# A change to a kernel

A Trainium2 kernel in raw Bass. Each change is traced through the code before it is run; then its result is given, and at the end why.

## The inputs

From the reference program:

~~~python
D_MODEL = 1024
BATCH = 1
SEQ = 128
DEPTH = 2
DEC_BATCH = 1
DEC_SEQ = 256
PAST_LEN = 128
GRID_W = 64
N_HEADS = 4
DK = D_MODEL // 8
DV = D_MODEL // 4
DK_TOT = N_HEADS * DK
DV_TOT = N_HEADS * DV
GATE_RANK = 16
GATE_TAU = 16.0
CHUNK = 64
N_GLA = (DEPTH + 1) // 2
N_MLSTM = DEPTH // 2
GLA_IN = 2 * DK_TOT + 2 * DV_TOT + 2 * GATE_RANK
MLSTM_IN = 2 * DK_TOT + 2 * DV_TOT + 4 * N_HEADS
N_GROUPS = 4
EXPERTS_PER_GROUP = 8
N_EXPERTS = N_GROUPS * EXPERTS_PER_GROUP
D_EXPERT = D_MODEL // 4
TOP_K_IN_GROUP = 2
DN_ALPHA = (2.0 * DEPTH) ** 0.25
DN_BETA = (8.0 * DEPTH) ** -0.25
LN_EPS = 1e-5
kernel_name = "hybrid_gla_mlstm_hmoe_diffusion_step"
F32 = jnp.float32
~~~

The reference program's inputs, by name, type and shape:

~~~text
x_prompt: float32 [1, 128, 1024]
x_sample: float32 [1, 256, 1024]
state_gla_S: float32 [1, 1, 2, 4, 128, 256]
state_mlstm_C: float32 [1, 1, 2, 4, 128, 256]
state_mlstm_n: float32 [1, 1, 2, 4, 128]
state_mlstm_m: float32 [1, 1, 2, 4]
c: float32 [1, 1024]
c_ctx: float32 [1024]
gla_w_in: float32 [1, 1024, 3104]
gla_w_gate: float32 [1, 2, 16, 512]
gla_b_gate: float32 [1, 2, 512]
gla_norm_g: float32 [1, 1024]
gla_w_out: float32 [1, 1024, 1024]
mlstm_w_in: float32 [1, 1024, 3088]
mlstm_b_gates: float32 [1, 4, 4]
mlstm_norm_g: float32 [1, 1024]
mlstm_w_out: float32 [1, 1024, 1024]
adaln_w: float32 [2, 1024, 6144]
adaln_b: float32 [2, 6144]
ln_g: float32 [2, 2, 1024]
ln_b: float32 [2, 2, 1024]
moe_w_group: float32 [2, 1024, 4]
moe_b_group: float32 [2, 4]
moe_w_expert: float32 [2, 1024, 32]
moe_b_expert: float32 [2, 32]
moe_w_gate: float32 [2, 32, 1024, 256]
moe_w_up: float32 [2, 32, 1024, 256]
moe_w_down: float32 [2, 32, 256, 1024]
~~~

## The kernel

This version passes the check below. Parts that the changes do not touch are left out, as marked.

~~~python
from contextlib import ExitStack
import numpy as np
import concourse.bass as bass
from concourse import mybir
F32 = mybir.dt.float32
BF16 = mybir.dt.bfloat16
I32 = mybir.dt.int32
ALU = mybir.AluOpType
ACT = mybir.ActivationFunctionType
AX = mybir.AxisListType.X
P = 128
D = 1024
KD = D // P
DEPTH = 2
N_CTX, N_LAT = 128, 256
N = N_CTX + N_LAT
NT = N // P
GRID_W = 64
H = 4
DK, DV = 128, 256
MV = DV // P
# ... lines 22 to 26 left out
NE = NGRP * EPG
DE = 256
# ... lines 29 to 31 left out
CAP = 64
NS = 2 * N
NSP = NS + CAP
MAXJ = N // CAP - 1
MAXL = (NS - 1) // CAP
SC = NS // P
G = 2
# ... lines 39 to 78 left out
ROW_GROUPS = ((0,), (1, 2), (3, 4, 5))
# ... lines 80 to 91 left out
def state_places(l):
    past, out = {}, []
    for lat, d, s, n, more in chain_steps((0, 1)):
        if more:
            key = (6 + n % 2, 0)
# ... lines 97 to 101 left out
def backbone_step(nc, A, O):
    ctx = ExitStack()
    with ctx:
        def sb(name, shape, dt=F32):
            return ctx.enter_context(nc.sbuf_tensor(name, shape, dt))
        def sem(name):
            return ctx.enter_context(nc.semaphore(name))
        bank = [ctx.enter_context(nc.psum_tensor(f"bank{i}", [P, 512], F32)) for i in range(8)]
# ... lines 110 to 147 left out
        cb = sb("cb", [P, KD, 2])
        ident = sb("ident", [P, P])
        alpha_i = sb("alpha_i", [P, P])
        ones = sb("ones", [P, P])
# ... lines 152 to 157 left out
        slot_f = sb("slot_f", [P, NS])
# ... lines 159 to 161 left out
        jcap = sb("jcap", [MAXL, MAXJ, NE])
        eidx = sb("eidx", [MAXL, MAXJ, NE])
# ... lines 164 to 166 left out
        rank_f = sb("rank_f", [MAXL, 1])
# ... lines 168 to 188 left out
        slot_i = early[:, 0:NS].bitcast(I32)
        post = early[:, 2 * NS:2 * NS + 3 * HALF].rearrange("p (a b) -> p a b", a=3)
# ... lines 191 to 234 left out
        xg = part("moe", KD, NSP)
        sel = part("moe", NT * NS // 2).bitcast(BF16).rearrange("p (a b) -> p a b", a=NT)
# ... lines 237 to 243 left out
        sg = part("moe", DE)
        hid = part("moe", DE)
        hidT = part("moe", FE, G * CAP)
        xs = part("moe", KD, G * CAP)
# ... lines 248 to 251 left out
        slots = sb("slots", [P, 2, NT])
        pcol = sb("pcol", [P, 1])
        colx = sb("colx", [P, MAXL])
# ... lines 255 to 262 left out
        early_i = early[:, NS:NS + NPAIR + NE].bitcast(I32)
        mb = sb("mb", [P, NT, NE], BF16)
        cnt = sb("cnt", [P, NE])
        cums = sb("cums", [P, NE])
        offs = sb("offs", [P, NE])
# ... lines 268 to 271 left out
        tokf = sb("tokf", [P, SC])
        toki = sb("toki", [P, SC], I32)
        xrows = [htok[:, t, :] for t in range(NT)] + [ysb[:, s, :] for s in range(2)] + [xlast]
        xrow = [hT[0:MAXL, 2 + i, 0:MAXJ * NE].rearrange("p (a b) -> p a b", a=MAXJ) for i in range(5)]
        xone = hT[0:MAXL, 7, 0:MAXJ * NE]
        xcol = sb("xcol", [MAXL, 3])
        xdiag = sb("xdiag", [MAXL, 3, MAXL])
        xlist = sb("xlist", [P, 2 * MAXL])
        xcount = sb("xcount", [1, 1])
        xlisti = sb("xlisti", [1, 2 * MAXL + 1], I32)
        S = {n: sem(n) for n in (
            "small_in", "c_in", "state_in", "consts", "sc_zero", "silu_c", "mod_sb", "mod_cols", "mod_ready", "h_a", "h_d", "gate_ps", "gate_ev", "glr_in",
            "bias_in", "gate_st", "tokens_in", "rows_in", "z_acc", "ln_var", "ln_std", "ln_coef", "hat_a", "hat_d", "turn_a", "turn_d",
            "ht_a", "ht_d", "x_new", "y_a", "y_d",
            "pj_ready", "pj_free", "gate_sp", "gate_d", "e_ready",
# ... lines 287 to 293 stand in the diff
        spread_in = [sem(f"spread_in{b}") for b in range(2)]
        rows_at = [sem(f"rows_at{b}") for b in range(SC)]
        x_in = [sem(f"x_in{y}") for y in range(2)]
        out_state = [sem(f"out_state{b}") for b in range(2)]
# ... lines 298 to 310 stand in the diff
            PJ_END.append([n + (h + 1) * PJ_HEAD + max(h - 1, 0) * MV for h in range(H)])
            PJ_QK.append([PJ_END[l][h] - PJ_HEAD + 2 for h in range(H)])
        row_store = nc.dram_tensor("row_store", [H, 2, 2, N], F32).ap()
        h_store = [nc.dram_tensor(f"h_store{l}", [N, D], F32).ap() for l in range(DEPTH)]
        gate_store = nc.dram_tensor("gate_store", [2 * DEPTH, 2, D], F32).ap()
        def den_at(t):
            return (t + 1) % NT
        block = ctx.enter_context(nc.Block())
        @block.sync
        def _(sp):
            sp.dma_start(cT[:, :, :], A["cT"]).then_inc(S["c_in"], 16)
            def load(what, src, width=PIECE):
                g, j = AT[what]
# ... lines 324 to 326 left out
            for what in PIECES:
                kind, l, n = what[0:3]
                if kind == "mod":
                    load(what, A["w_mod"][l * MROUNDS * KD + n])
# ... lines 331 to 336 left out
                if kind == "in":
                    load(what, A["w_in"][(l * H + n) * 3 + what[3]])
                    continue
                if kind == "out":
                    at = sum(OUT_K[:what[3]])
                    load(what, A["w_out"][l * G_OUT + n, :, at * HALF:(at + OUT_K[what[3]]) * HALF], OUT_K[what[3]] * HALF)
                    continue
                if n > 0 or what[3] > 0:
# ... lines 345 to 351 left out
                def bring(i, u, j):
                    sp.dma_start(ring[:, u, j, :], A["w_moe"][bass.ds((l * NE + G * i + u) * 3 + j, 1)].rearrange("a p n -> p (a n)"))\
                      .then_inc(landed[u][j], 16)
                def up_weights(i):
# ... lines 356 to 358 left out
                    if isinstance(i, int) and i == 0:
# ... lines 360 to 364 left out
                def down_weights(i):
                    if not (isinstance(i, int) and i == 0):
                        sp.wait_ge(S["yb_ready"], i + p0)
                    for u in range(G):
                        if isinstance(i, int) and i == 0:
# ... lines 370 to 380 left out
                sp.wait_ge(S["lists"], l + 1)
                n_ext = sp.value_load(xlisti[0:1, 2 * MAXL:2 * MAXL + 1], min_val=0, max_val=MAXL)
                with sp.If(n_ext > 0):
                    with sp.Fori(0, n_ext) as i:
                        e = sp.value_load(xlisti[0:1, bass.ds(i, 1)], min_val=0, max_val=NE - 1)
                        for j, freed in enumerate(("u0", "gu", "yb")):
                            sp.wait_ge(X[l][freed], i + 1)
                            sp.dma_start(ring[:, 0, X_SLOT[j], :],
                                         A["w_moe"][bass.ds((e + l * NE) * 3 + j, 1)].rearrange("a p n -> p (a n)"))\
                              .then_inc(X[l][f"l{j}"], 16)
# ... lines 391 to 398 left out
        def _(pool):
            steps = [0]
            def own(ins):
                steps[0] += 1
                ins.then_inc(S["pool_step"], 1)
                pool.wait_ge(S["pool_step"], steps[0])
# ... lines 405 to 413 left out
            def bring_rows(x):
                pool.wait_ge(S["gate_st"], 32 * (x + 1))
                pool.dma_start(gate_row[:, :, :], gate_store[x:x + 1].broadcast_to([P, 2, D])).then_inc(S["rows_in"], 16)
                pool.dma_start(ln_row[:, :, :], A["lnrows"][x:x + 1].broadcast_to([P, 2, D])).then_inc(S["rows_in"], 16)
            def affine(x):
                pool.wait_ge(S["rows_in"], 32 * (x + 1))
                for t in range(NT):
# ... lines 421 to 424 left out
                    pool.sem_inc(S["x_new"], 1)
            def gather_rows(l):
                pool.wait_ge(S["h_out"], 16 * NT * (l + 1))
                for n, group in enumerate(ROW_GROUPS):
                    pool.wait_ge(S["tok_sb"], l * len(ROW_GROUPS) + n + 1)
                    for b in group:
                        pool.indirect_dma_start(out=xrows[b], out_offset=None, in_=h_store[l][:, :],
                                                in_offset=bass.IndirectOffsetOnAxis(ap=toki[:, b:b + 1], axis=0)).then_inc(rows_at[b], 16)
            bring_bias(0, 0)
            ready = lambda ins: ins.then_inc(S["consts"], 1)
            ready(pool.memset(ones[:, :], 1.0))
# ... lines 436 to 439 left out
            own(pool.memset(ident[:, :], 0.0))
            ready(pool.affine_select(out=ident[:, :], in_=ident[:, :], compare_op=ALU.not_equal, fill=1.0,
# ... lines 442 to 532 left out
            for b in range(2):
                pool.wait_ge(out_state[b], 16 * DEPTH * H)
        @block.tensor
        def _(pe):
            n_pj = [0]
            def pj():
                n = n_pj[0]
                n_pj[0] += 1
                if n >= 2:
                    pe.wait_ge(S["pj_free"], n - 1)
                return bank[n % 2]
# ... lines 544 to 572 left out
            def project_half(l, h, i):
# ... lines 574 to 592 left out
                if i % 2 == 1:
                    ins.then_inc(S["pj_ready"], 1)
# ... lines 595 to 597 left out
            def turn_out(l, h):
                pe.wait_ge(S["og_ready"], l * H + h + 1)
                for m in range(MV):
# ... lines 601 to 603 left out
                    ins.then_inc(S["pj_ready"], 1)
# ... lines 605 to 668 left out
            def attend_mlstm(h):
# ... lines 670 to 715 left out
                project(1, h + 1, PJ_HEAD - 1)
            def chain(l, h, inter, fill, den):
# ... lines 718 to 722 left out
                for s in range(4):
                    fill(s)
                    for lat in (1, 0):
                        here = [(d, n, more) for la, d, x, n, more in steps if la == lat and x == s]
# ... lines 727 to 731 left out
                        if here and (s > 0 or lat):
                            if s > 0:
                                for d, n, more in here:
                                    pe.wait_ge(S["state_ready"], made[lat, d, s - 1])
                            srcs = [st0[:, d * H + h, :] if s == 0 else st[:, 2 * lat + d, s % 2, :] for d, n, more in here]
                            if den is not None:
                                for (d, n, more), src in zip(here, srcs):
                                    den(d, n, src)
                            for (d, n, more), src in zip(here, srcs):
                                ins = inter(d, n, src)
                        make = [(d, n) for d, n, more in here if more]
                        for i, (d, n) in enumerate(make):
# ... lines 744 to 766 left out
            def turn_hat(x, t):
                for y in range(2):
# ... lines 769 to 771 left out
                    for k in range(4):
                        ins = pe.transpose(b[:, k * P:(k + 1) * P], ztok[:, t, (4 * y + k) * P:(4 * y + k + 1) * P], ident[:, :])
                    ins.then_inc(S[("turn_a", "turn_d")[y]], 1)
            def logits(l, t):
                w = NGRP + NE
                c = slice(t * w, (t + 1) * w)
                mm(bank[5][:, c], ones[0:1, :], brt[0:1, l, :], True, False)
# ... lines 779 to 782 left out
                if t == NT - 1:
                    ins.then_inc(S["rt_ready"], 1)
            def out_projection(l):
# ... lines 786 to 791 left out
                for m in range(MV):
                    for t in range(NT):
                        ins = pe.transpose(bank[TURN_BANK[m]][:, t * P:(t + 1) * P], num[:, t, m * P:(m + 1) * P], ident[:, :])
                    ins.then_inc(S["ot_ready"], 1)
                pe.wait_ge(S["ot_sb"], (l + 1) * MV)
# ... lines 797 to 810 left out
            def route(l):
                for t in range(NT):
                    for q in range(2):
                        b = pj()
                        for k in range(4):
                            ins = pe.transpose(b[:, k * P:(k + 1) * P], hT[:, 4 * q + k, t * P:(t + 1) * P], ident[:, :])
                        ins.then_inc(S["pj_ready"], 1)
# ... lines 818 to 820 left out
                pe.wait_ge(S["assign"], l + 1)
# ... lines 822 to 826 left out
                ins.then_inc(S["ranks"], 1)
            def gather(l):
                add_input(l, EARLY_SUMS)
                for n, group in enumerate(ROW_GROUPS):
                    pe.wait_ge(S["slots"], l * len(ROW_GROUPS) + n + 1)
                    if n:
                        pe.wait_ge(S["tok_sb"], l * len(ROW_GROUPS) + n)
                    for b in group:
                        for t in range(NT):
                            ins = mm(bank[6][:, b:b + 1], sel[:, t, b * P:(b + 1) * P], tokid[:, t:t + 1], t == 0, t == NT - 1)
                    ins.then_inc(S["tok_ps"], 1)
                if l == 0:
                    mod_turn(1, 2)
# ... lines 840 to 857 stand in the diff
                    for u in pair:
                        at = (k - j * KD // 2) * 2 * DE
                        ins = pe.matmul(bank[6][u * CAP:(u + 1) * CAP, :], xs[:, k, u * CAP:(u + 1) * CAP],
                                        ring[:, u, j, at:at + 2 * DE], start=k == 0, stop=k == KD - 1, skip_group_check=True)
                        if sig is not None and k == (j + 1) * KD // 2 - 1:
                            ins.then_inc(sig, 1)
                return ins
            def turn_hidden(sig):
                for f in range(FE):
                    ins = pe.transpose(bank[7][:, f * P:(f + 1) * P], hid[:, f * P:(f + 1) * P], ident[:, :])
                ins.then_inc(sig, 1)
            def down(y, sig, slot=2, pair=range(G)):
                for f in range(FE):
                    for u in pair:
                        w = ring[:, u, slot, f * D + y * D // 2:f * D + (y + 1) * D // 2]
                        ins = pe.matmul(bank[7 - y][u * CAP:(u + 1) * CAP, :], hidT[:, f, u * CAP:(u + 1) * CAP], w,
                                        start=f == 0, stop=f == FE - 1, skip_group_check=True)
                ins.then_inc(sig, 1)
            def add_pair(have, n, sig):
                for y in range(2):
                    pe.wait_ge(have[y], n)
                    for t in (1, 2, 0):
                        ins = pe.matmul(bank[2 * t + y][:, :], cwp[:, t * P:(t + 1) * P], ysb[:, min(t, 1), y * HALF:(y + 1) * HALF],
                                        start=False, stop=False, skip_group_check=True)
                ins.then_inc(sig, 1)
            def add_input(l, sums):
                for t, y in sums:
                    pe.wait_ge(S["x_new"], NT * 2 * l + t + 1)
                    pe.matmul(bank[2 * t + y][:, :], alpha_i[:, :], xtok[:, t, y * HALF:(y + 1) * HALF],
                              start=True, stop=False, skip_group_check=True)
            def extra_up(j, sig):
                for k in range(j * KD // 2, (j + 1) * KD // 2):
                    at = (k - j * KD // 2) * 2 * DE
                    for u in range(2):
                        ins = pe.matmul(bank[6][u * CAP:(u + 1) * CAP, 0:DE], xs[:, k, 0:CAP], ring[:, 0, X_SLOT[j], at + u * DE:at + (u + 1) * DE],
                                        start=k == 0, stop=k == KD - 1, skip_group_check=True)
                ins.then_inc(sig, 1)
            def extra_down(sig):
                for f in range(FE):
                    for y in range(2):
                        w = ring[:, 0, X_SLOT[2], f * D + y * HALF:f * D + (y + 1) * HALF]
                        ins = pe.matmul(bank[7][y * CAP:(y + 1) * CAP, :], hidT[:, f, CAP:2 * CAP], w,
                                        start=f == 0, stop=f == FE - 1, skip_group_check=True)
                ins.then_inc(sig, 1)
            def extra_add(lat, ctx, n, sig):
                for t in (1, 2, 0):
                    if t != 2:
                        pe.wait_ge(lat if t else ctx, n)
                    for y in range(2):
                        r = slice(y * CAP, (y + 1) * CAP)
                        ins = pe.matmul(bank[2 * t + y][:, :], cwp[r, t * P:(t + 1) * P], ysb[r, min(t, 1), y * HALF:(y + 1) * HALF],
                                        start=False, stop=False, skip_group_check=True)
                ins.then_inc(sig, 1)
            def experts(l):
# ... lines 912 to 915 left out
                def up_first(i):
                    pe.wait_ge(S["xs_ready"], i + (p0 + 1))
                    if not isinstance(i, int):
                        pe.wait_ge(S["hid_ready"], i + p0)
                    if not (isinstance(i, int) and i == 0):
                        pe.wait_ge(S["yb_sb"], i + p0 - (0 if isinstance(i, int) else 1))
# ... lines 922 to 928 left out
                def turn_step(i):
                    pe.wait_ge(S["hid_ready"], i + (p0 + 1))
                    if not (isinstance(i, int) and i == 0):
                        pe.wait_ge(S["ya_sb"], i + p0)
                    pe.sem_inc(used[1], G)
                    turn_hidden(S["ht_ready"])
                def down_step(i, last=False):
# ... lines 936 to 942 left out
                    if not (last or isinstance(i, int) and i == 0):
                        pe.wait_ge(S["hid_ready"], i + (p0 + 2))
                    down(1, S["yb_ready"], 0 if last else 2)
                def add_step(i, last=False):
                    pe.wait_ge(S["cw_ready"], i + (p0 + 1))
                    add_pair((S["ya_sb"], S["yb_sb"]), i + (p0 + 1), S["comb_done"])
                    if not last:
                        pe.sem_inc(used[2], G)
# ... lines 951 to 956 stand in the diff
                up_first(1)
                up_second(1)
                add_step(0)
                with pe.Fori(2, NPAIR) as i:
                    up_first(i)
                    turn_step(i - 1)
                    up_second(i)
                    down_step(i - 1)
                    add_step(i - 1)
                pe.wait_ge(S["yb_ready"], p0 + NPAIR - 1)
                pe.sem_inc(X[l]["u0"], 1)
                turn_step(NPAIR - 1)
                pe.sem_inc(X[l]["gu"], 1)
                down_step(NPAIR - 1, last=True)
                add_step(NPAIR - 1, last=True)
                for u in range(G):
                    pe.sem_inc(landed[u][2], 16)
                pe.sem_inc(X[l]["yb"], 1)
                pe.wait_ge(S["comb_done"], p0 + NPAIR)
                pe.sem_inc(X[l]["cb"], 1)
                pe.wait_ge(S["lists"], l + 1)
                n_ext = pe.value_load(xlisti[0:1, 2 * MAXL:2 * MAXL + 1], min_val=0, max_val=MAXL)
                with pe.If(n_ext > 0):
                    with pe.Fori(0, n_ext) as i:
                        pe.wait_ge(X[l]["xs"], i + 1)
                        pe.wait_ge(X[l]["l0"], i * 16 + 16)
                        extra_up(0, X[l]["u0"])
                        pe.wait_ge(X[l]["l1"], i * 16 + 16)
                        extra_up(1, X[l]["gu"])
                        pe.wait_ge(X[l]["hid"], i + 1)
                        turn_hidden(X[l]["ht"])
# ... lines 988 to 994 stand in the diff
                pe.sem_inc(S["acc_done"], 1)
            pe.wait_ge(S["silu_c"], 1)
            for l in range(DEPTH):
                if l == 0:
                    for i in range(KD):
                        mod_piece(0, i)
                    pe.wait_ge(S["consts"], N_CONST)
                    mod_turn(0, 0)
# ... lines 1003 to 1005 left out
                    b = pj()
# ... lines 1007 to 1009 left out
                    ins.then_inc(S["pj_ready"], 1)
# ... lines 1011 to 1019 left out
                else:
                    pe.wait_ge(S["wgt_in"], 64)
                    b = pj()
# ... lines 1023 to 1026 left out
                    ins.then_inc(S["pj_ready"], 1)
                for n in range(PJ_HEAD):
# ... lines 1029 to 1032 left out
                if l == 1:
                    pe.wait_ge(S["v_ones"], 2)
                    pe.wait_ge(S["rows_ready"], 1)
                    for y, r in enumerate((urow, ulr, mir)):
                        for d in range(2):
                            for t in range(NT):
                                i = (y * 2 + d) * NT + (den_at(t) if y == 2 else t)
                                pe.transpose(bank[7][:, i * H:(i + 1) * H], r[0:H, d, t * P:(t + 1) * P], ident[0:H, 0:H])
# ... lines 1041 to 1049 left out
                pe.sem_inc(S["heads_done"], 1)
# ... lines 1051 to 1058 left out
        def _(act):
# ... lines 1060 to 1067 left out
            def own(ins):
                steps[0] += 1
                ins.then_inc(S["act_step"], 1)
                act.wait_ge(S["act_step"], steps[0])
            def pj():
                n_pj[0] += 1
                act.wait_ge(S["pj_ready"], n_pj[0])
                return bank[(n_pj[0] - 1) % 2]
            def free(ins):
                ins.then_inc(S["pj_free"], 1)
            def project(l, h, n):
# ... lines 1079 to 1085 left out
                o = pj()
                if n < 2:
                    ins = f((qT, kT)[n][:, b, :], o[:, 0:N], ACT.Copy, scale=float(DK) ** -0.5 if n == 0 else 1.0)
                else:
                    both = vr[:, b, n - 2, :].rearrange("p (a c) -> p a c", a=2)
                    ins = f(both[:, :, 0:DV], o[:, :].rearrange("p (a c) -> p a c", a=2), ACT.Copy)
                free(ins)
# ... lines 1093 to 1103 left out
            def keep_out(l, h):
                for m in range(MV):
                    k = MV * h + m
                    free(f(oT[:, k, :], pj()[:, 0:N], ACT.Copy, scale=hng[:, l, k:k + 1]))
            def attend_gla(h):
                for d in range(2):
# ... lines 1110 to 1112 left out
                    f(ktok[:, d, :, :], bank[7][:, 0:N], ACT.Copy).then_inc(S["kt_sb"], 1)
# ... lines 1114 to 1118 left out
                for n in range(1, PJ_HEAD):
                    if n == PJ_HEAD - 1:
# ... lines 1121 to 1123 left out
            def take_sums(h):
                act.wait_ge(S["rd_ready"], h + 1)
                for t in range(NT):
                    src = bank[2][:, t * DV:(t + 1) * DV] if t < 2 else bank[3][:, 0:DV]
                    n = den_at(t)
                    ins = f(num[:, t, :], src, ACT.Copy, scale=rden[:, 0, n:n + 1])
                ins.then_inc(S["num_cp"], 1)
            def bring_rows(h):
                if h >= 2:
                    act.wait_ge(S["qe_ready"], h - 1)
                act.dma_start(spread[h % 2], row_store[h:h + 1].broadcast_to([P, 2, 2, N])).then_inc(spread_in[h % 2], 16)
            def attend_mlstm(h):
# ... lines 1136 to 1139 left out
                for d in range(2):
                    for t in range(NT):
                        ins = f(ktok[:, d, t, :], bank[7][:, t * P:(t + 1) * P], ACT.Copy,
# ... lines 1143 to 1149 left out
                for n in range(1, PJ_HEAD):
# ... lines 1151 to 1154 left out
                    if n == PJ_HEAD - 1:
# ... lines 1156 to 1177 left out
            def keep_hat(x, t):
# ... lines 1179 to 1181 left out
                for k in range(4):
                    ins = f(hT[:, k, t * P:(t + 1) * P], b[:, k * P:(k + 1) * P], ACT.Identity, scale=cg[:, k, s:s + 1], bias=cb[:, k, s:s + 1])
# ... lines 1184 to 1202 left out
            for l in range(DEPTH):
                if l == 0:
                    act.wait_ge(S["small_in"], N_SMALL)
                    act.wait_ge(S["consts"], N_CONST)
                    for h in range(H):
                        ins = f(wglr4[:, :, h * 2 * RANK:(h + 1) * 2 * RANK], wglr, ACT.Copy)
# ... lines 1209 to 1211 left out
                    free(f(glow, pj()[:, 0:N], ACT.Copy))
# ... lines 1213 to 1223 left out
                    for n in range(2, PJ_HEAD):
                        project(l, 0, n)
                else:
                    o = pj()
                    for y in range(4):
                        ins = f(graw[0:H, y, :], o[32 * y:32 * y + H, 0:N], ACT.Copy)
                    free(ins)
# ... lines 1231 to 1235 left out
                    for n in range(PJ_HEAD - 1):
# ... lines 1237 to 1243 left out
                    for y, r in enumerate((wrow, einr)):
                        act.dma_start(row_store[:, :, y, :], r[0:H]).then_inc(S["rows_out"], 16)
                    project(l, 0, PJ_HEAD - 1)
                    act.wait_ge(S["colps"], 1)
                    f(cols[:, :, :], bank[7][:, 0:18 * H], ACT.Copy)
                    f(dec[:, :, :], bank[7][:, 96:96 + 2 * H * NCH], ACT.Copy).then_inc(S["colsb"], 1)
# ... lines 1250 to 1258 left out
                for m in range(MV):
                    k = MV * (H - 1) + m
                    act.wait_ge(S["ot_ready"], l * MV + m + 1)
                    f(oT[:, k, :], bank[TURN_BANK[m]][:, 0:N], ACT.Copy, scale=hng[:, l, k:k + 1]).then_inc(S["ot_sb"], 1)
# ... lines 1263 to 1265 left out
                for t in range(NT):
                    for q in range(2):
                        free(f(htok[:, t, q * 512:(q + 1) * 512], pj()[:, :], ACT.Copy))
                    act.wait_ge(S["pj_free"], n_pj[0])
                    act.dma_start(h_store[l][t * P:(t + 1) * P, :], htok[:, t, :]).then_inc(S["h_out"], 16)
                act.wait_ge(S["gexp_in"], 2 * l + 1)
                f(gsc[:, :, :], gsc[:, :, :], ACT.Exp).then_inc(S["gexp"], 1)
                act.wait_ge(S["gexp_in"], 2 * l + 2)
# ... lines 1274 to 1281 stand in the diff
                act.wait_ge(S["pj_free"], n_pj[0])
                act.sem_inc(S["xg_ready"], 1)
                e0 = l * NE
                p0 = l * NE // G
                def gate(i):
                    act.wait_ge(S["gu_ready"], i + (p0 + 1))
                    f(sg, bank[6][:, 0:DE], ACT.Silu).then_inc(S["sg_ready"], 1)
                def keep_hidden(i):
                    act.wait_ge(S["ht_ready"], i + (p0 + 1))
                    f(hidT.rearrange("p a b -> p (a b)"), bank[7][:, 0:FE * P], ACT.Copy).then_inc(S["ht_sb"], 1)
# ... lines 1292 to 1298 left out
                act.wait_ge(S["lists"], l + 1)
                n_ext = act.value_load(xlisti[0:1, 2 * MAXL:2 * MAXL + 1], min_val=0, max_val=MAXL)
                with act.If(n_ext > 0):
                    with act.Fori(0, n_ext) as i:
                        act.wait_ge(X[l]["gu"], i + 2)
                        f(sg[CAP:P], bank[6][0:CAP, 0:DE], ACT.Silu).then_inc(X[l]["sg"], 1)
                        act.wait_ge(X[l]["ht"], i + 1)
                        f(hidT[:, :, CAP:P], bank[7][:, 0:FE * P].rearrange("p (a b) -> p a b", a=FE)[:, :, CAP:P], ACT.Copy).then_inc(X[l]["hts"], 1)
# ... lines 1307 to 1316 left out
        def _(dve):
            steps = [0]
            def own(ins):
                steps[0] += 1
                ins.then_inc(S["dve_step"], 1)
                dve.wait_ge(S["dve_step"], steps[0])
# ... lines 1323 to 1334 left out
            def mod_columns(l, r):
# ... lines 1336 to 1343 left out
                dve.sem_inc(S["mod_ready"], 1)
# ... lines 1345 to 1350 left out
            def fold(x):
                l, p = AFTER[x]
                scale, shift = (mod[:, l, i * KD:(i + 1) * KD, :] for i in (p + 1, p))
                behind(dve.tensor_tensor(cg[:, :, :], scale, lng[:, x, :].unsqueeze(2).broadcast_to([P, KD, 2]), ALU.mult))
                own(dve.tensor_tensor(cb[:, :, :], scale, lnb[:, x, :].unsqueeze(2).broadcast_to([P, KD, 2]), ALU.mult))
                own(dve.tensor_tensor(cb[:, :, :], cb[:, :, :], shift, ALU.add))
# ... lines 1357 to 1388 left out
            def keep_hat(x, t):
# ... lines 1390 to 1392 left out
                for k in range(4):
                    ins = dve.tensor_scalar(hT[:, 4 + k, t * P:(t + 1) * P], b[:, k * P:(k + 1) * P], cg[:, 4 + k, s:s + 1],
                                            cb[:, 4 + k, s:s + 1], ALU.mult, ALU.add)
                ins.then_inc(S["ht_d"], 1)
            def states(l, h, dirs, n_ds, between):
                step = 0
                for lat, d, s, n, more in chain_steps(dirs):
                    if not more:
# ... lines 1401 to 1446 left out
            def denominators(h, d):
# ... lines 1448 to 1452 left out
                if d == 0:
                    dve.sem_inc(S["rd_ready"], 1)
# ... lines 1455 to 1462 left out
            def gates(y):
# ... lines 1464 to 1478 left out
                dve.sem_inc(S["gate_d"], 1)
# ... lines 1480 to 1492 left out
            for l in range(DEPTH):
# ... lines 1494 to 1506 left out
                else:
                    dve.wait_ge(S["pj_free"], N_PJ_L0 + 1)
                    own(dve.tensor_tensor(graw[0:H], graw[0:H], bgt[:, :].unsqueeze(2).broadcast_to([H, 4, N]), ALU.add))
                    dve.sem_inc(S["exp_in"], 1)
# ... lines 1511 to 1536 left out
                    dve.sem_inc(S["exp_in"], 1)
# ... lines 1538 to 1560 left out
                for h in range(H):
                    b = h % 2
                    if l == 0:
# ... lines 1564 to 1584 left out
                        dve.sem_inc(S["fin_state"], 1)
# ... lines 1586 to 1593 left out
                    else:
# ... lines 1595 to 1609 left out
                        dve.sem_inc(S["fin_state"], 1)
# ... lines 1611 to 1614 left out
                if l == 1:
                    dve.sem_inc(S["fin_m"], 1)
# ... lines 1617 to 1628 left out
                def first(onehot, scores, top, pm, w):
                    behind(dve.tensor_reduce(top, scores, AX, ALU.max))
                    catch_up()
                    own(dve.tensor_tensor(onehot, scores, top.unsqueeze(2).broadcast_to([P, NT, w]), ALU.is_equal))
                    own(dve.tensor_tensor(onehot, onehot, ramp[:, EPG - w:EPG].unsqueeze(1).broadcast_to([P, NT, w]), ALU.mult))
                    own(dve.tensor_reduce(pm, onehot, AX, ALU.max))
                    own(dve.tensor_tensor(onehot, onehot, pm.unsqueeze(2).broadcast_to([P, NT, w]), ALU.is_equal))
                for b in range(2):
                    dve.wait_ge(out_state[b], 16 * H * (l + 1))
                dve.wait_ge(S["rt_ready"], l + 1)
# ... lines 1639 to 1641 left out
                own(dve.tensor_tensor(gsc[:, :, :], gl, R["gmax"][:, :].unsqueeze(2).broadcast_to([P, NT, NGRP]), ALU.subtract))
                dve.sem_inc(S["gexp_in"], 1)
                for t in range(NT):
                    behind(dve.tensor_tensor(e4[:, t], lgt[:, t, NGRP:].rearrange("p (g e) -> p g e", g=NGRP),
                                             goh[:, t, :].unsqueeze(2).broadcast_to([P, NGRP, EPG]), ALU.mult))
                catch_up()
                own(dve.tensor_reduce(es[:, :, :], e4[:, :, :, :].rearrange("p t g e -> p t e g"), AX, ALU.add))
# ... lines 1649 to 1652 left out
                dve.sem_inc(S["gexp_in"], 1)
                for y in range(2):
                    for t in range(NT):
                        behind(dve.tensor_tensor(o12[:, y, t, :].rearrange("p (g e) -> p g e", g=NGRP),
                                                 goh[:, t, :].unsqueeze(2).broadcast_to([P, NGRP, EPG]),
                                                 eoh[:, y, t, :].unsqueeze(1).broadcast_to([P, NGRP, EPG]), ALU.mult))
                catch_up()
                dve.tensor_tensor(mb[:, :, :], o12[:, 0], o12[:, 1], ALU.add).then_inc(S["assign"], 1)
                dve.wait_ge(S["ranks"], l + 1)
                ranks = bank[7][:, 0:NT * NE].rearrange("p (a b) -> p a b", a=NT)
                total = bank[7][:, NT * NE:(NT + 1) * NE]
                both = lambda a: a.unsqueeze(1).broadcast_to([P, 2, NT, NE])
                own(dve.tensor_tensor_scan(cums[:, :], ones[:, 0:NE], total, 0.0, ALU.mult, ALU.add))
                own(dve.tensor_tensor(offs[:, :], cums[:, :], total, ALU.subtract))
                own(dve.tensor_tensor(slt[:, :, :], offs[:, :].unsqueeze(1).broadcast_to([P, NT, NE]), ranks, ALU.add))
                own(dve.tensor_tensor(prod[:, :, :, :], o12[:, :], both(slt[:, :, :]), ALU.mult))
                own(dve.tensor_reduce(slots[:, :, :], prod[:, :, :, :], AX, ALU.add))
                def tokens_of(n):
                    at = l * len(ROW_GROUPS) + n + 1
                    dve.wait_ge(S["tok_ps"], at)
                    c = slice(ROW_GROUPS[n][0], ROW_GROUPS[n][-1] + 1)
                    own(dve.tensor_scalar(tokf[:, c], bank[6][:, c], float(N // 2), None, ALU.add))
                    dve.tensor_copy(toki[:, c], tokf[:, c]).then_inc(S["tok_sb"], 1)
                for n, group in enumerate(ROW_GROUPS):
                    c = slice(group[0] * P, (group[-1] + 1) * P)
                    for t in range(NT):
                        behind(dve.tensor_scalar(sel[:, t, c], slot_f[:, c], slots[:, 0, t:t + 1], None, ALU.is_equal))
# ... lines 1680 to 1682 left out
                    for t in range(NT):
                        behind(dve.scalar_tensor_tensor(out=sel[:, t, c], in0=slot_f[:, c], scalar=slots[:, 1, t:t + 1],
                                                        in1=sel[:, t, c], op0=ALU.is_equal, op1=ALU.add))
                    catch_up()
                    dve.sem_inc(S["slots"], 1)
                own(dve.memset(xg[:, :, NS:NSP], 0.0))
                tokens_of(len(ROW_GROUPS) - 1)
                if l == 0:
                    mod_rows(1, 2)
                behind(dve.tensor_copy(cnt[:, :], total))
                behind(dve.tensor_copy(offi[:, :], offs[0:1, :]))
                own(dve.tensor_tensor(prod[:, :, :, :], o12[:, :], both(ranks), ALU.mult))
                own(dve.tensor_reduce(rk[:, :, :], prod[:, :, :, :], AX, ALU.add))
                own(dve.tensor_tensor(prod[:, :, :, :], o12[:, :], both(e64[:, :].unsqueeze(1).broadcast_to([P, NT, NE])), ALU.mult))
                own(dve.tensor_reduce(qw[:, 0:2, :], prod[:, :, :, :], AX, ALU.add))
                dve.wait_ge(S["gexp"], 2 * l + 2)
                own(dve.tensor_reduce(R["gsum"][:, :], gsc[:, :, :], AX, ALU.add))
# ... lines 1700 to 1704 left out
                own(dve.tensor_tensor(qw[:, 0:2, :], qw[:, 0:2, :], rk[:, :, :], ALU.add))
                own(dve.tensor_scalar(far[:, :, :], rk[:, :, :], float(CAP), None, ALU.is_ge))
                for j in range(2, BLOCKS):
                    own(dve.scalar_tensor_tensor(out=far[:, :, :], in0=rk[:, :, :], scalar=float(CAP * j), in1=far[:, :, :],
                                                 op0=ALU.is_ge, op1=ALU.add))
                own(dve.scalar_tensor_tensor(out=qw[:, 0:2, :], in0=far[:, :, :], scalar=float(FAR - CAP), in1=qw[:, 0:2, :],
                                             op0=ALU.mult, op1=ALU.add))
                behind(dve.tensor_tensor(diag[:, :, :, :].rearrange("p a b c -> p (a b) c"), ident[:, :].unsqueeze(1).broadcast_to([P, 4 * NT, P]),
# ... lines 1713 to 1742 stand in the diff
                        ins = take(off[u], u)
                    ins.then_inc(S["xs_ready"], 1)
                def keep_hidden(i):
                    dve.wait_ge(S["sg_ready"], i + (p0 + 1))
                    dve.tensor_tensor(hid, sg, bank[6][:, DE:2 * DE], ALU.mult).then_inc(S["hid_ready"], 1)
                def gated(b, y):
                    for s in (1, 0):
                        ins = dve.tensor_tensor(ysb[:, s, y * HALF:(y + 1) * HALF], b, gate_row[:, s, y * HALF:(y + 1) * HALF], ALU.mult)
                    return ins
                def keep_y(i):
                    dve.wait_ge(S["ya_ready"], i + (p0 + 1))
                    if not (isinstance(i, int) and p0 + i == 0):
# ... lines 1755 to 1758 left out
                def weights(col, step, done):
                    dve.tensor_copy(pcol[:, :], col).then_inc(step, 1)
                    dve.wait_ge(step, done + 1)
                    dve.scalar_tensor_tensor(out=cwp, in0=qrow[:, 0, :], scalar=pcol[:, 0:1], in1=qrow[:, 2, :],
                                             op0=ALU.is_equal, op1=ALU.mult).then_inc(step, 1)
                    dve.scalar_tensor_tensor(out=ctmp, in0=qrow[:, 1, :], scalar=pcol[:, 0:1], in1=qrow[:, 3, :],
                                             op0=ALU.is_equal, op1=ALU.mult).then_inc(step, 1)
                    dve.wait_ge(step, done + 3)
                    return dve.tensor_tensor(cwp, cwp, ctmp, ALU.add)
                def pair_weights(i):
# ... lines 1769 to 1776 stand in the diff
                behind(dve.tensor_copy(xlisti[:, 0:2 * MAXL], xlist[0:1, :]))
                behind(dve.tensor_copy(xlisti[:, 2 * MAXL:2 * MAXL + 1], xcount[:, :]))
                own(dve.tensor_scalar(colx[:, :], xlist[:, 0:MAXL], float(CAP), colw[:, 0:1], ALU.mult, ALU.add))
                own(dve.scalar_tensor_tensor(out=colx[:, :], in0=bank[7][:, 2 * MAXL:3 * MAXL], scalar=float(FAR // CAP), in1=colx[:, :],
                                             op0=ALU.mult, op1=ALU.add))
                dve.sem_inc(S["lists"], 1)
                dve.wait_ge(S["rows_in"], 32 * (2 * l + 2))
# ... lines 1784 to 1797 left out
                pair_weights(NPAIR - 1)
                keep_y(NPAIR - 1)
                n_ext = dve.value_load(xlisti[0:1, 2 * MAXL:2 * MAXL + 1], min_val=0, max_val=MAXL)
                with dve.If(n_ext > 0):
                    with dve.Fori(0, n_ext) as i:
                        off = dve.value_load(xlisti[0:1, bass.ds(i + MAXL, 1)], min_val=0, max_val=NS)
                        dve.wait_ge(X[l]["gu"], i + 1)
                        take(off, 0).then_inc(X[l]["xs"], 1)
# ... lines 1806 to 1812 stand in the diff
                                r, c = slice(y * CAP, (y + 1) * CAP), slice(y * HALF, (y + 1) * HALF)
                                ins = dve.tensor_tensor(ysb[r, s, c], bank[7][r, :], gate_row[r, s, c], ALU.mult)
                            ins.then_inc(done, 1)
                dve.wait_ge(S["acc_done"], l + 1)
                x = 2 * l + 1
                if l == 0:
                    fold(x)
                dve.wait_ge(S["rows_in"], 32 * (x + 1))
# ... lines 1821 to 1832 left out
def kernel(x_prompt, x_sample, state_gla_S, state_mlstm_C, state_mlstm_n, state_mlstm_m, c, c_ctx,
# ... lines 1834 to 1849 left out
    w_mod = np.asarray(adaln_w).reshape(DEPTH, KD, P, MROUNDS, PIECE).transpose(0, 3, 1, 2, 4).reshape(DEPTH * MROUNDS * KD, P, PIECE)
# ... lines 1851 to 1863 left out
    w_moe = np.stack([
        up[:, :, 0:D // 2].reshape(DEPTH, NE, KD // 2, P, 2 * DE).transpose(0, 1, 3, 2, 4).reshape(DEPTH, NE, P, PIECE),
        up[:, :, D // 2:D].reshape(DEPTH, NE, KD // 2, P, 2 * DE).transpose(0, 1, 3, 2, 4).reshape(DEPTH, NE, P, PIECE),
        np.asarray(moe_w_down).reshape(DEPTH, NE, FE, P, D).transpose(0, 1, 3, 2, 4).reshape(DEPTH, NE, P, PIECE)], 2)
# ... lines 1868 to 1872 left out
    small = [feat(np.asarray(ln_g).reshape(2 * DEPTH, D)), feat(np.asarray(ln_b).reshape(2 * DEPTH, D)),
             feat(np.stack([np.asarray(gla_norm_g[0]), np.asarray(mlstm_norm_g[0])])), emb(N_LAT // GRID_W), emb(GRID_W),
             rows(gla_w_in[0], r_[go:go + 2 * RANK]), feat(np.asarray(gla_b_gate[0]).reshape(-1)),
             np.concatenate([np.asarray(moe_w_group), np.asarray(moe_w_expert)], 2)
               .reshape(DEPTH, KD, P, NGRP + NE).transpose(2, 0, 1, 3)]
# ... lines 1878 to 1884 left out
    modbias = np.zeros((DEPTH * MROUNDS, CT, P // CT, MODN), np.float32)
    modbias[:, :, 0:2, :] = np.asarray(adaln_b).reshape(DEPTH * MROUNDS, CT, 1, MODN)
# ... lines 1887 to 1892 left out
    ins = {
# ... lines 1894 to 1900 left out
        "modbias": modbias.reshape(DEPTH * MROUNDS, P, MODN),
        "lnrows": np.stack([np.asarray(ln_g).reshape(2 * DEPTH, D), np.asarray(ln_b).reshape(2 * DEPTH, D)], 1),
        "small": small, "tiny": tiny,
        "w_mod": w_mod, "w_in": np.stack(w_in), "w_out": np.stack(w_out), "w_moe": w_moe.reshape(DEPTH * NE * 3, P, PIECE),
# ... lines 1905 to 1907 left out
    ins = {n: np.ascontiguousarray(a) for n, a in ins.items()}
# ... lines 1909 to 1915 left out
~~~

## The check

Each version is built for the chip and then run in the instruction-level simulator with its race detector on. The run must end, and the outputs must be finite and agree with the reference within bounds. A version can fail by a data race, a semaphore race, a deadlock, NaN or inf, wrong values, a read of memory that it has not written, or a refusal by the build. The simulator fills memory that was never written with NaN and refuses most reads of bytes that still belong to an earlier tile.

## Change 1, to the kernel above

~~~diff
--- before.py
+++ after.py
@@ -287,7 +287,7 @@
             "scaled", "am_sum", "qe_ready", "ot_ready", "ot_sb", "kt_ready", "kt_sb", "sc_ready", "am_ready", "num_ready", "ds_ready",
             "state_ready", "hvar", "hstd", "hcoef", "hnorm", "og_ready", "rd_ready", "num_cp",
             "fin_state",
-            "h_out", "tok_ps", "tok_sb", "rt_ready", "list_col", "list_row", "gexp_in", "gexp", "assign", "ranks", "slots", "lists", "diag_ready", "xg_ready",
+            "h_out", "tok_ps", "tok_sb", "rt_ready", "list_col", "list_row", "up_ready", "up_free", "gexp_in", "gexp", "assign", "ranks", "slots", "lists", "diag_ready", "xg_ready",
             "cw_ready", "cw_step", "comb_done", "acc_done", "xs_ready", "gu_ready", "sg_ready", "hid_ready", "ht_ready", "ht_sb", "ya_ready", "yb_ready", "ya_sb", "yb_sb",
             "rows_ready", "rows_out", "weight_ready", "exp_in", "exp_out", "colps", "colsb", "y_out", "m_out", "fin_m",
             "dve_step", "act_step", "pool_step", "heads_done", "wgt_in", "v_ones", "wgate_in")}
@@ -298,13 +298,13 @@
         last_down = [sem(f"last_down{u}") for u in range(G)]
         used = [sem(f"used{j}") for j in range(3)]
         landed = [[sem(f"landed{u}_{j}") for j in range(3)] for u in range(G)]
-        X = [{n: sem(f"x{n}{l}") for n in ("l0", "l1", "l2", "xs", "u0", "gu", "sg", "hid", "ht", "hts", "yb", "yas", "ybs", "cw", "ws", "cb")} for l in range(DEPTH)]
+        X = [{n: sem(f"x{n}{l}") for n in ("l0", "l1", "l2", "xs", "u0", "gu", "sg", "hid", "ht", "hts", "yb", "yas", "ybs", "cw", "cb")} for l in range(DEPTH)]
         SMALL = [(small[:, :], A["small"]), (tiny[:, :], A["tiny"])]
         N_SMALL = 16 * len(SMALL)
         N_CONST = 20
         PJ_HEAD = 2 + NT
         PJ_FRONT = [1, 1]
-        N_PJ_L0 = PJ_FRONT[0] + H * (PJ_HEAD + MV) - MV + 2 * NT + 2 * SC + 4
+        N_PJ_L0 = PJ_FRONT[0] + H * (PJ_HEAD + MV) - MV + 2 * NT + SC + 4
         PJ_END, PJ_QK = [], []
         for l in range(DEPTH):
             n = l * N_PJ_L0 + PJ_FRONT[l]
@@ -840,18 +840,23 @@
                 for s in range(SC):
                     pe.wait_ge(rows_at[s], 16 * (l + 1))
                     for q in range(2):
-                        b = pj()
+                        if q == 0:
+                            b = pj()
+                        else:
+                            b = bank[6 + s % 2]
+                            if s == 0:
+                                pe.wait_ge(S["tok_sb"], (l + 1) * len(ROW_GROUPS))
+                            if s == 1:
+                                pe.wait_ge(S["diag_ready"], l + 1)
+                            if s >= 2:
+                                pe.wait_ge(S["up_free"], l * SC + s - 1)
                         for k in range(4):
                             ins = pe.transpose(b[:, k * P:(k + 1) * P], xrows[s][:, (4 * q + k) * P:(4 * q + k + 1) * P], ident[:, :])
-                        ins.then_inc(S["pj_ready"], 1)
+                        ins.then_inc(S[("pj_ready", "up_ready")[q]], 1)
                     if s == NT - 1:
-                        pe.wait_ge(S["diag_ready"], l + 1)
                         for y in range(4):
                             b = pj()
                             mm(b[:, 0:N], ones[:, :], diag[:, y].rearrange("p a b -> p (a b)"), True, True).then_inc(S["pj_ready"], 1)
-                pe.wait_ge(S["list_col"], l + 1)
-                pe.matmul(bank[7][:, 0:3 * MAXL], ones[0:MAXL, :], xdiag[:, :, :].rearrange("p a b -> p (a b)"),
-                          start=True, stop=True, skip_group_check=True).then_inc(S["list_row"], 1)
                 pe.wait_ge(S["pj_free"], n_pj[0])
             def up_half(j, sig=None, pair=range(G)):
                 for k in range(j * KD // 2, (j + 1) * KD // 2):
@@ -951,6 +956,9 @@
                 up_first(0)
                 up_second(0)
                 add_input(l, HIDDEN_SUMS)
+                pe.wait_ge(S["list_col"], l + 1)
+                pe.matmul(bank[7][:, 0:3 * MAXL], ones[0:MAXL, :], xdiag[:, :, :].rearrange("p a b -> p (a b)"),
+                          start=True, stop=True, skip_group_check=True).then_inc(S["list_row"], 1)
                 turn_step(0)
                 down_step(0)
                 add_input(l, VALUE_SUMS)
@@ -988,7 +996,7 @@
                         pe.wait_ge(X[l]["hts"], i + 1)
                         pe.wait_ge(X[l]["l2"], i * 16 + 16)
                         extra_down(X[l]["yb"])
-                        pe.wait_ge(X[l]["cw"], i + 1)
+                        pe.wait_ge(X[l]["cw"], i * 4 + 4)
                         extra_add(X[l]["yas"], X[l]["ybs"], i + 1, X[l]["cb"])
                         pe.wait_ge(X[l]["cb"], i + 2)
                 pe.sem_inc(used[2], G)
@@ -1274,8 +1282,7 @@
                 f(R["dd"][:, :], R["dd"][:, :], ACT.Exp).then_inc(S["gexp"], 1)
                 act.wait_ge(S["slots"], l * len(ROW_GROUPS) + 1)
                 for s in range(SC):
-                    for q in range(2):
-                        free(f(xg[:, 4 * q:4 * q + 4, s * P:(s + 1) * P], pj()[:, :].rearrange("p (a c) -> p a c", a=4), ACT.Copy))
+                    free(f(xg[:, 0:4, s * P:(s + 1) * P], pj()[:, :].rearrange("p (a c) -> p a c", a=4), ACT.Copy))
                     if s == NT - 1:
                         for y in range(4):
                             free(f(qrow[:, y, :], pj()[:, 0:N], ACT.Copy))
@@ -1713,30 +1720,20 @@
                                          qw[:, :, :].rearrange("p a b -> p (a b)").unsqueeze(2).broadcast_to([P, 4 * NT, P]), ALU.mult))
                 catch_up()
                 dve.sem_inc(S["diag_ready"], 1)
-                ob = lambda a: a[0:MAXL, :].unsqueeze(1).broadcast_to([MAXL, MAXJ, NE])
-                more, pos, start, key, pick = xrow
-                own(dve.tensor_tensor(more, ob(cnt), jcap[:, :, :], ALU.is_gt))
-                flat = lambda a: a.rearrange("p a b -> p (a b)")
-                own(dve.memset(xone, 1.0))
-                own(dve.tensor_tensor_scan(flat(pos), xone, flat(more), 0.0, ALU.mult, ALU.add))
-                own(dve.tensor_tensor(key, pos, more, ALU.mult))
-                own(dve.tensor_copy(xcount[:, :], flat(pos)[0:1, MAXJ * NE - 1:MAXJ * NE]))
-                own(dve.tensor_tensor(start, ob(offs), jcap[:, :, :], ALU.add))
-                own(dve.tensor_scalar(start, start, float(-NS), None, ALU.add))
-                for y, what in enumerate((eidx[:, :, :], start, jcap[:, :, :])):
-                    own(dve.scalar_tensor_tensor(out=pick, in0=key, scalar=rank_f[:, 0:1], in1=what, op0=ALU.is_equal, op1=ALU.mult))
-                    own(dve.tensor_reduce(xcol[:, y:y + 1], flat(pick), AX, ALU.add))
-                for y in range(3):
-                    own(dve.tensor_scalar(xdiag[:, y, :], ident[0:MAXL, 0:MAXL], xcol[:, y:y + 1], None, ALU.mult))
-                dve.sem_inc(S["list_col"], 1)
                 if l == 0:
                     mod_columns(1, 2)
+                for s in range(SC):
+                    dve.wait_ge(S["up_ready"], l * SC + s + 1)
+                    dve.tensor_copy(xg[:, 4:8, s * P:(s + 1) * P], bank[6 + s % 2][:, :].rearrange("p (a c) -> p a c", a=4)).then_inc(S["up_free"], 1)
                 e0 = l * NE
                 p0 = l * NE // G
                 def take(off, u):
                     return dve.tensor_copy(xs[:, :, u * CAP:(u + 1) * CAP], xg[:, :, bass.ds(off, CAP)])
                 def bring_x(i):
                     off = [dve.value_load(offi[0:1, bass.ds(i * G + u, 1)], min_val=0, max_val=NS) for u in range(G)]
+                    if isinstance(i, int) and i == 0:
+                        dve.wait_ge(S["xg_ready"], l + 1)
+                        dve.wait_ge(S["up_free"], (l + 1) * SC)
                     if not (isinstance(i, int) and p0 + i == 0):
                         dve.wait_ge(S["gu_ready"], i + p0)
                     for u in range(G):
@@ -1769,8 +1766,23 @@
                     if not (isinstance(i, int) and p0 + i == 0):
                         dve.wait_ge(S["comb_done"], i + p0)
                     weights(colq[:, bass.ds(i, 1)], S["cw_step"], i * 3 + 3 * p0).then_inc(S["cw_ready"], 1)
-                dve.wait_ge(S["xg_ready"], l + 1)
                 bring_x(0)
+                ob = lambda a: a[0:MAXL, :].unsqueeze(1).broadcast_to([MAXL, MAXJ, NE])
+                more, pos, start, key, pick = xrow
+                own(dve.tensor_tensor(more, ob(cnt), jcap[:, :, :], ALU.is_gt))
+                flat = lambda a: a.rearrange("p a b -> p (a b)")
+                own(dve.memset(xone, 1.0))
+                own(dve.tensor_tensor_scan(flat(pos), xone, flat(more), 0.0, ALU.mult, ALU.add))
+                own(dve.tensor_tensor(key, pos, more, ALU.mult))
+                own(dve.tensor_copy(xcount[:, :], flat(pos)[0:1, MAXJ * NE - 1:MAXJ * NE]))
+                own(dve.tensor_tensor(start, ob(offs), jcap[:, :, :], ALU.add))
+                own(dve.tensor_scalar(start, start, float(-NS), None, ALU.add))
+                for y, what in enumerate((eidx[:, :, :], start, jcap[:, :, :])):
+                    own(dve.scalar_tensor_tensor(out=pick, in0=key, scalar=rank_f[:, 0:1], in1=what, op0=ALU.is_equal, op1=ALU.mult))
+                    own(dve.tensor_reduce(xcol[:, y:y + 1], flat(pick), AX, ALU.add))
+                for y in range(3):
+                    own(dve.tensor_scalar(xdiag[:, y, :], ident[0:MAXL, 0:MAXL], xcol[:, y:y + 1], None, ALU.mult))
+                dve.sem_inc(S["list_col"], 1)
                 dve.wait_ge(S["list_row"], l + 1)
                 own(dve.tensor_copy(xlist[:, 0:MAXL], bank[7][:, 0:MAXL]))
                 own(dve.tensor_scalar(xlist[:, MAXL:2 * MAXL], bank[7][:, MAXL:2 * MAXL], float(NS), None, ALU.add))
@@ -1806,7 +1818,7 @@
                         dve.wait_ge(X[l]["sg"], i + 1)
                         dve.tensor_tensor(hid[CAP:P], sg[CAP:P], bank[6][CAP:P, 0:DE], ALU.mult).then_inc(X[l]["hid"], 1)
                         dve.wait_ge(X[l]["cb"], i + 1)
-                        weights(colx[:, bass.ds(i, 1)], X[l]["ws"], i * 3).then_inc(X[l]["cw"], 1)
+                        weights(colx[:, bass.ds(i, 1)], X[l]["cw"], i * 4).then_inc(X[l]["cw"], 1)
                         dve.wait_ge(X[l]["yb"], i + 2)
                         for s, done in ((1, X[l]["yas"]), (0, X[l]["ybs"])):
                             for y in range(2):
~~~

### Trace

1. Hunks in order.
- Semaphore list: `up_ready` and `up_free` are added. `ws` leaves both `X[l]` sets.
- `N_PJ_L0`: `2 * SC` becomes `SC`.
- PE `gather`: the q=1 transposes leave `pj()` for `bank[6 + s % 2]` with three waits. The diag wait moves from s=2 to s=1. The list matmul into bank 7 leaves `gather`.
- PE `experts`: the list matmul reappears between `add_input(l, HIDDEN_SUMS)` and `turn_step(0)`.
- PE extra loop: the wait on `X[l]["cw"]` becomes `i * 4 + 4`.
- ACT: one copy per s, into `xg[:, 0:4]`.
- DVE: the list block moves behind `bring_x(0)`. `mod_columns(1, 2)` now follows `diag_ready`. Six copies of `xg[:, 4:8]` are added. `bring_x` gets the `xg_ready` and `up_free` waits.
- DVE extra loop: `weights` steps on `X[l]["cw"]` with `i * 4`.

2. Number of semaphores. Two are added in S, and two are removed as `xws0` and `xws1`. The total is unchanged, so the limit is no nearer.

3. pj counting. NS = 768, so SC = 6. PE calls `pj()` in `gather` once for each of six s and four times at s=2, which is 10. ACT calls it six times plus four, in the order s0, s1, s2, y0..y3, s3, s4, s5, matching PE. The constant falls from 2*6+4 to 6+4, so the DVE wait on `N_PJ_L0 + 1` and `PJ_END` follow the real count. The drop of 6 is even, so the parity of `n % 2` in layer 1 is as before.

4. Bank 6 at s=0. Who else has unread data there? The token columns are read by `own(dve.tensor_scalar(tokf[:, c], bank[6][:, c], ...))`, completed before the `toki` copy increments `tok_sb`. PE waits `(l + 1) * len(ROW_GROUPS)`: 3 in layer 0, 6 in layer 1, the last group each time. That closes the tokens.

5. Bank 7 at s=1. It holds `ranks` and `total`. The last readers are the `cnt` copy and the `prod` product with `both(ranks)`. Both sit before `catch_up()` and `dve.sem_inc(S["diag_ready"], 1)`. PE waits `diag_ready` at `l + 1`. The diagonal matmuls at s=2 need the same signal and come later in PE order.

6. What does `mod_turn(1, 2)` write, given that `mod_columns(1, 2)` now runs beside s=0 and s=1? Its body is left out. Bank 7 is excluded by the printed order of the passing code: `mod_columns` stood after `list_col`, which released a PE matmul into bank 7, and nothing printed held that matmul for the columns. Bank 6 cannot be excluded this way, since its next user was `up_first(0)`, held by `xs_ready`. No `pj()` call is made for it, as the count in step 3 has no term for it. This remains the unseen point, and no printed line shows a fault.

7. The two-bank rotation. s=0 goes to bank 6, s=1 to bank 7. s=2 returns to bank 6 with a wait on `up_free >= l*6 + 1`, which is the completed copy of s=0. s=5 goes to bank 7 with a wait on `l*6 + 4`, the copy of s=3. DVE waits `up_ready >= l*6 + s + 1`, attached to the last of four transposes; the Trainium skill (tensor engine page) says matmuls complete in program order, so all four are in. In layer 1, s=0 and s=1 have no `up_free` wait, but steps 4 and 5 cover them. DVE reads one bank while PE writes the other, so no collision on bank × quadrant arises.

8. Can the loop stall? DVE reaches it after `diag_ready` and, in layer 0, after the columns, whose turn PE issues before s=0. PE at s=1 needs `diag_ready`, which needs `gexp >= 2l+2`; ACT does that before its copies. PE at s=2 needs the first DVE copy, whose `up_ready` came at s=0. Row gathers depend on `tok_sb` and `h_out` only. No cycle appears.

9. The new writer of `xg[:, 4:8]`. Each operand is fp32 PSUM [128, 4, 128] into SBUF, legal for DVE. The six columns blocks cover 0..767; the tail is DVE's own memset, completed by `own`. If the region aliases something ACT used earlier, DVE has waited `gexp` at `2 * l + 2`, which follows that ACT work. Ordering against PE formerly came by `pj_ready` and now by `up_ready` from the same point of PE's program.

10. The reader of xg. `bring_x(0)` is called with the int 0 in both layers, so both new waits run: `xg_ready >= l + 1` and `up_free >= (l + 1) * 6`. The second also makes DVE's own writes complete before `take` reads them. `xg_ready` still follows ACT's `pj_free` wait and so covers `qrow`.

11. Bank 6 and `up_first(0)`. PE leaves `gather` with no wait on `up_free`. Its first write to bank 6 waits `xs_ready >= p0 + 1`, which comes after DVE saw all six copies complete.

12. The moved list matmul. It waits `list_col >= l + 1`; DVE sends that after `bring_x(0)`, and by then bank 7 is free (s=5 copied). Does DVE's wait on `list_row` close a cycle? PE must pass `up_first(0)`, `up_second(0)` and `HIDDEN_SUMS`. The first needs `xs_ready`, already sent. The printed waits ahead of i=0 name no hidden result of DVE; `up_second` is left out. `add_input` needs `x_new` from Pool, whose inputs are of the earlier norm. SP waits `lists` only after its pair loads. No cycle is shown.

13. Then `turn_step(0)` writes bank 7. Could DVE still be reading the lists? It waits `hid_ready >= p0 + 1`. No `keep_hidden(0)` stands before `dve.sem_inc(S["lists"], 1)` in the printed text, and each bank 7 read there is in `own`. So the turn is ordered behind them. ACT's gate reads bank 6 meanwhile, another bank.

14. List scratch in `hT` slices 2 to 7, now written later. PE's reads of hT in `route` and `logits` precede `assign` and `rt_ready` work. The next writer is the hat copy after `acc_done`. `cnt`, `offs`, `xcol` and `xdiag` are separate tensors written by nobody in between. `xcount` and `xlist` are written before `xlisti` is copied, as before.

15. The extra expert's `cw`. Trip 0: copy gives 1, wait 1; two products give 3, wait 3; the sum gives 4; PE waits 4. Trip 1 starts at 4, waits 5 and 7, ends at 8; PE waits 8. Trip i ends at 4i+4. DVE alone increments, and no wait of PE can be met by a middle step. DVE's `cb >= i + 1` still protects `cwp`.

16. Weighing. The riskiest access is PE's s=0 transposes into bank 6; `pe.wait_ge(S["tok_sb"], (l + 1) * len(ROW_GROUPS))` closes it against the tokens, and only the hidden bank of `mod_turn(1, 2)` could reopen it as a data race. The counts, rotation and moved list block all hold, so a pass is the forecast.

Verdict before the run: it passes the check (chance of passing: 83 in 100).

### Result

The version passed the check. It also gave the right result on a Trainium2 chip.

## Why change 1 passed

A near version failed with a data race:

~~~text
PsumBankConflict: PSUM bank conflict (core 0): DVE READ(bank6) and the earlier PE WRITE(bank6) both use PSUM bank 6, partitions 0-31, and nothing orders them: the earlier instruction is PE instruction #1872 and engine DVE is only synchronized with PE instructions through #1864.
Prior Instruction I-3056 :  PE Matmult out=[dt.float32@bank6_set+384:[[512, 128], [1, 128]]] in=[dt.float32@ident_set:[[128, 128], [1, 128]], dt.float32@region_set+12800:[[24492, 128], [1, 128]]] start_tensor_calc=True stop_tensor_calc=True is_transpose=True tile_size=(128, 128) tile_position=(0, 0)  update:S[up_ready]++1
[cut]
~~~

From that version to this one:

~~~diff
--- before.py
+++ after.py
@@ -845,4 +845,6 @@
                         else:
                             b = bank[6 + s % 2]
+                            if s == 0:
+                                pe.wait_ge(S["tok_sb"], (l + 1) * len(ROW_GROUPS))
                             if s == 1:
                                 pe.wait_ge(S["diag_ready"], l + 1)
~~~

The weakest point is the reuse of bank 6. At s=0, q=1, `b = bank[6 + s % 2]` makes PE write the bank where the token columns lie, and DVE reads the last group's columns with `own(dve.tensor_scalar(tokf[:, c], bank[6][:, c], ...))`. The wait on `rows_at[0]` proves only that the first row group has been handled. The line that holds is `pe.wait_ge(S["tok_sb"], (l + 1) * len(ROW_GROUPS))`: 3 in layer 0, 6 in layer 1, reached only after the last read has completed.

The near version lacks exactly that wait. Its message names a PE transpose with `update:S[up_ready]++1` at bank 6 and a DVE read of bank 6, with DVE synchronized only through PE #1864 and the write at #1872. The read is likely the last `tokf` read. The gap of eight would fit four q=0 and four q=1 transposes after the `tok_ps` matmul.

In the kernel before the change q=1 took a `pj()` bank, and the next printed write to bank 6 was `up_first(0)`, behind `xs_ready`. The rule, that PE and DVE may not use one PSUM bank and quadrant unordered, comes from the message and from the Trainium skill's PSUM page. Bank 7 at s=1 is held by `diag_ready`, and later rotations by `up_free`.

The trace in hindsight. The forecast was right. Step 4 decided it: it asks who still has unread data in bank 6 and closes on the `tok_sb` wait, the line the near version lacks. Steps 5, 7, 10 and 11 close the remaining printed bank and `xg` hand-overs. Step 6 left the bank written by `mod_turn(1, 2)` open because its body is left out; the clean simulator run settles that no conflict was met there. Step 12 rested partly on the left-out body of `up_second` and on left-out SP lines; the run settles that there is no deadlock. Step 13 holds on printed lines: none from `bring_x(0)` to `dve.sem_inc(S["lists"], 1)` is left out, and none of them calls `keep_hidden(0)`.

To carry over. When transposes move from a guarded rotation into PSUM banks that held other results, check for the first trip of each bank that the writer waits for the last read of the old contents; a wait on data derived from an earlier group of those results does not cover the last group.
